# A change to a kernel

A Trainium2 kernel in raw Bass. Each change is traced through the code before it is run; then its result is given, and at the end why.

## The inputs

From the reference program:

~~~python
D_MODEL = 1024
BATCH = 1
SEQ = 256
DEPTH = 2
EPS = 1e-6
PLE_DIM = 256
N_BRANCHES = 4
CONV_CH = 512
CONV_K = 31
SSM_HEADS = 8
SSM_HEAD_DIM = 64
SSM_INNER = SSM_HEADS * SSM_HEAD_DIM
SSM_GROUPS = 2
SSM_STATE = 64
SSM_CONV = 5
SSM_CONV_CH = SSM_INNER + 2 * SSM_GROUPS * SSM_STATE
SSM_CHUNK = 128
ATT_PATTERNS = ((128, 1), (512, 4), (2048, 16))
ATT_GROUPS = len(ATT_PATTERNS)
ATT_HEADS = 8
ATT_HEAD_DIM = 64
ATT_WIDTH = ATT_HEADS * ATT_HEAD_DIM
REL_BUCKETS = 32
REL_MAX_DIST = 1024
FNET_GROUPS = 4
FNET_GROUP_DIM = 128
FNET_WIDTH = FNET_GROUPS * FNET_GROUP_DIM
FFN_DIM = 2816
N_EXPERTS = 8
TOP_K = 2
EXPERT_DIM = 3584
ATT_IN_COLS = 3 * ATT_GROUPS * ATT_WIDTH
CONV_IN_COLS = 2 * CONV_CH
SSM_IN_COLS = SSM_INNER + SSM_CONV_CH + 2 * SSM_HEADS
FNET_IN_COLS = FNET_WIDTH
OFF_CONV = ATT_IN_COLS
OFF_SSM = OFF_CONV + CONV_IN_COLS
OFF_FNET = OFF_SSM + SSM_IN_COLS
IN_COLS = OFF_FNET + FNET_IN_COLS
kernel_name = 'hybrid_parallel_mixer_encoder'
~~~

The reference program's inputs, by name, type and shape:

~~~text
x: float32 [1, 256, 1024]
p: float32 [2, 1, 256, 256]
rel_bias: float32 [32, 24]
norm_mix: float32 [2, 1024]
w_in: float32 [2, 1024, 7440]
conv_dw: float32 [2, 31, 512]
conv_dw_b: float32 [2, 512]
conv_ln_g: float32 [2, 512]
conv_ln_b: float32 [2, 512]
conv_out: float32 [2, 512, 1024]
ssm_conv_w: float32 [2, 5, 768]
ssm_conv_b: float32 [2, 768]
ssm_a_log: float32 [2, 2, 8]
ssm_dt_bias: float32 [2, 2, 8]
ssm_d: float32 [2, 8]
ssm_norm: float32 [2, 512]
ssm_out: float32 [2, 512, 1024]
attn_out: float32 [2, 512, 1024]
fnet_out: float32 [2, 512, 1024]
w_gate: float32 [2, 4, 1024, 1024]
b_gate: float32 [2, 4, 1024]
w_out: float32 [2, 1024, 1024]
norm_ffn: float32 [2, 1024]
ffn_w1: float32 [1, 1024, 2816]
ffn_w3: float32 [1, 1024, 2816]
ffn_w2: float32 [1, 2816, 1024]
moe_router: float32 [1, 1024, 8]
moe_w1: float32 [1, 8, 1024, 3584]
moe_w3: float32 [1, 8, 1024, 3584]
moe_w2: float32 [1, 8, 3584, 1024]
ple_gate: float32 [2, 1024, 1024]
ple_proj: float32 [2, 256, 1024]
final_norm: float32 [1024]
~~~

## The kernel

This version passes the check below. Parts that the changes do not touch are left out, as marked.

~~~python
from contextlib import ExitStack
import math
import numpy as np
import concourse.bass as bass
from concourse import mybir
F32 = mybir.dt.float32
F32R = mybir.dt.float32r
I32 = mybir.dt.int32
U32 = mybir.dt.uint32
ACT = mybir.ActivationFunctionType
ALU = mybir.AluOpType
AX_X = mybir.AxisListType.X
P = 128
D_MODEL = 1024
SEQ = 256
# ... lines 16 to 19 left out
CONV_CH, CONV_K = 512, 31
SSM_HEADS, SSM_HEAD_DIM, SSM_GROUPS, SSM_STATE, SSM_CONV = 8, 64, 2, 64, 5
SSM_INNER = SSM_HEADS * SSM_HEAD_DIM
SSM_CONV_CH = SSM_INNER + 2 * SSM_GROUPS * SSM_STATE
ATT_PATTERNS = ((128, 1), (512, 4), (2048, 16))
ATT_GROUPS, ATT_HEADS, ATT_HEAD_DIM = 3, 8, 64
# ... lines 26 to 37 left out
CT = CONV_CH // P
XT = SSM_CONV_CH // P
DT = 2 * SSM_HEADS
PAD = CONV_K // 2
SPAD = SSM_CONV // 2
HALF = SEQ
BLK = 2048
RING = 6
COLS = BLK // KT
# ... lines 47 to 56 left out
UNIT = BLK // 2
SLOTS = 6
# ... lines 59 to 63 left out
assert DENSE_UNITS % SLOTS == 0 and PASS_UNITS % SLOTS == 0
assert MIX_BLOCKS <= MIX_ROUNDS * RING and PLE_BLOCKS < RING and 3 * EXP_CHUNKS % RING == 0
_PARAMS = (("b_gate", N_BRANCHES * KT),
           ("conv_dw", CONV_K * CT), ("conv_b", CT), ("ln_g", CT), ("ln_b", CT),
           ("ssm_w", SSM_CONV * XT), ("ssm_b", XT), ("ssm_norm", CT),
# ... lines 69 to 86 left out
N_PROJ = 59
DTC = 20
SSM_HC = 7
SSM_YC = 6
RC_EXP, RC_MASK = 6, 13
T_XBC, T_Z, T_DT, T_FN, T_V = 8, 14, 18, 19, 23
T_Q = T_V + 12
# ... lines 94 to 101 stand in the diff
GK = ATT_GROUPS * SEQ
def trunk_program(nc, x, wm, wd, we, wp, pk_in, cst_in, onehot, relb, out):
    ctx = ExitStack()
    with ctx:
        def sb(name, shape, dt=F32):
            return ctx.enter_context(nc.sbuf_tensor(name, shape, dt))
        def sem(name):
            return ctx.enter_context(nc.semaphore(name))
        scratch = nc.dram_tensor("bias_rows", [ATT_HEADS, ATT_GROUPS, 2 * SEQ], F32)
        with nc.sbuf_tensor("ring", [P, RING, BLK], F32) as ring:
            pass
        ring_lo = sb("ring_lo", [P, RING, BLK], F32R)
# ... lines 114 to 120 left out
        xbcp = sb("xbcp", [P, XT, SEQ + 2 * SPAD])
        glu = sb("glu", [P, CT, SEQ + 2 * PAD])
# ... lines 123 to 130 left out
        glu_a = msb("glu_a", [P, 2, 2, SEQ])
        glu_s = msb("glu_s", [P, 2, 2, SEQ])
        qk = msb("qk", [P, 2 * ATT_GROUPS, HP, SEQ])
        cvfa = msb("cvfa", [P, 2 * CT * SEQ])
# ... lines 135 to 147 left out
        bias0 = msb("bias0", [P, TT, GK])
        xbc = msb("xbc", [P, XT, SEQ])
        ybr = msb("ybr", [P, N_BRANCHES * CT, SEQ])
# ... lines 151 to 155 left out
        cv = view(cvfa[:, :], 0, [CT, SEQ], "p (c t) -> p c t", c=CT)
        fa = view(cvfa[:, :], CT * SEQ, [2, TT, 2 * P], "p (a t c) -> p a t c", a=2, t=TT)
        cvx = view(glu_a[:, :, :, :], 0, [CT, SEQ], "p (c t) -> p c t", c=CT)
        ys = view(glu_s[:, :, :, :], 0, [TT, SSM_INNER], "p (t c) -> p t c", t=TT)
        ysq = view(dg[:, :, :], 0, [SSM_INNER], "p c -> p c")
        fu = ybr[:, 0:CT, :]
        z = view(ybr[:, :, :], 2 * CT * SEQ, [TT, SSM_INNER], "p (t c) -> p t c", t=TT)
        xs = view(ybr[:, :, :], 3 * CT * SEQ, [TT, SSM_INNER], "p (t c) -> p t c", t=TT)
# ... lines 164 to 170 left out
        whi = sb("whi", [P, SLOTS, UNIT], F32R)
        wlo = sb("wlo", [P, SLOTS, UNIT], F32R)
# ... lines 173 to 196 left out
        def par(name, i=0, n=1):
            return pk[:, AT[name] + i:AT[name] + i + n]
# ... lines 199 to 207 left out
        s_relW = sem("bias_rows_written")
        s_pk = sem("params_loaded")
# ... lines 210 to 218 left out
        s_pf = sem("proj_tile_copied")
        s_glu = sem("glu_ready")
        s_cvw = sem("conv_chain")
# ... lines 222 to 261 left out
        s_br = sem("branch_tile_ready")
        s_sg = sem("gate_ready")
        s_bt = sem("gated_tile")
        s_mz = sem("mix_zeroed")
        s_bm = sem("mix_tile_ready")
        s_wo = sem("w_out_tile_ready")
# ... lines 268 to 275 stand in the diff
        s_il = sem("late_input_lo")
        s_lbh = sem("late_branch_hi")
        s_lbl = sem("late_branch_lo")
        s_xh = sem("ffn_input_hi")
        s_xl = sem("ffn_input_lo")
        s_wh = sem("weight_unit_hi")
# ... lines 282 to 308 left out
        s_step = sem("pool_step")
        def wait_block(eng, r, j):
            eng.wait_ge(s_loaded[j % RING], (r + (j // RING + 1)) * 16)
        def load_block(eng, j, src, used=None):
            if used is not None:
                eng.wait_ge(*used)
            eng.dma_start(ring[:, j % RING, :], src).then_inc(s_loaded[j % RING], 16)
        def skip_block(eng, j, used):
            if used is not None:
                eng.wait_ge(*used)
            eng.sem_inc(s_loaded[j % RING], 16)
        def mixer_used(l, j):
            if j < PROJ_BLOCKS:
                return s_pj, l * N_PROJ + (2 * j + 2 + (1 if j >= 9 else 0))
            if j < MIX_BLOCKS - LATE_BLOCKS:
                b, k = divmod(j - PROJ_BLOCKS, BRANCH_BLOCKS)
# ... lines 325 to 334 left out
        def tile_w(j, half):
            return [ring[:, j % RING, k * COLS + half * P:k * COLS + half * P + P] for k in range(KT)]
        block = ctx.enter_context(nc.Block())
        @block.sync
        def _(sp):
# ... lines 340 to 342 left out
            sp.dma_start(pk[:, :], pk_in[0]).then_inc(s_pk, 16)
# ... lines 344 to 398 left out
        def _(pe):
            def chain(dst, lhs, rhs):
                for k, (a, b) in enumerate(zip(lhs, rhs)):
                    m = pe.matmul(dst, a, b, start=k == 0, stop=k == len(lhs) - 1)
# ... lines 403 to 409 left out
            def project(l):
                base = l * N_PROJ
                def room(t):
                    if t >= 4:
                        pe.wait_ge(s_pf, base + (t - 3))
                def weights(j, k, lo, n):
                    at = (k % 4) * COLS + lo
                    return (whi[:, (2 * j + k // 4) % SLOTS, at:at + n],
                            ring_lo[:, j % RING, k * COLS + lo:k * COLS + lo + n])
# ... lines 419 to 428 stand in the diff
                    m.then_inc(s_pj, 1)
                def feature_major(j, t):
                    for half in range(2):
                        room(t + half)
                        product(bank((t + half) % 4, 0, SEQ), j,
                                lambda k: (weights(j, k, half * P, P), (xn_high(k), xlo[:, k, :])), half == 0)
                def token_major(j, t):
                    for tt in range(TT):
                        room(t + tt)
                        sl = slice(tt * P, tt * P + P)
# ... lines 439 to 449 left out
                pe.wait_ge(s_pk, l * 16 + 16)
                for tt in range(TT):
                    m = chain(bank(t % 4, tt * DT, DT), [xn[:, k, tt * P:tt * P + P] for k in range(KT)],
                              [par("w_dt", k * DT, DT) for k in range(KT)])
# ... lines 454 to 463 left out
            def query_key(l, i, t):
# ... lines 465 to 467 left out
                pe.wait_ge(s_pf, l * N_PROJ + i * 12 + (T_Q + t - 3))
                chain(bank(4 + t % 4, 0, SEQ), tile_w(j, t % 2),
                      [xn[:, k, :] for k in range(KT)]).then_inc(s_pj, 1)
            def fnet(l):
                pe.wait_ge(s_pf, l * N_PROJ + T_Q)
# ... lines 473 to 489 left out
            def conv_norm(l, second):
                if second:
                    pe.wait_ge(s_lnc, l * 5 + 2)
                else:
                    pe.wait_ge(s_cvw, l * (CT * CONV_K) + CT * CONV_K)
                chain(bank(7, second * SEQ, SEQ), [con("ones")] * CT, [cv[:, t, :] for t in range(CT)]).then_inc(s_lns, 1)
            def x_token_major(l):
                pe.wait_ge(s_xa, l * XT + XT)
                pe.wait_ge(s_f1c, l * FNET_GROUPS + FNET_GROUPS)
                for tt in range(TT):
                    for c in range(CT):
                        m = pe.transpose(bank(4 + tt, c * P, P), xbc[:, c, tt * P:tt * P + P], con("ident"))
                    m.then_inc(s_xt, 1)
            def ssm_prep(l):
                pe.wait_ge(s_f2c, l * FNET_GROUPS + FNET_GROUPS)
                for g in range(SSM_GROUPS):
# ... lines 506 to 508 left out
                    for tt in range(TT):
                        m = pe.matmul(bank(6 + g, tt * SEQ, SEQ), xbc[lo:lo + SSM_STATE, CT, tt * P:tt * P + P],
                                      xbc[lo:lo + SSM_STATE, CT + 1, :], start=True, stop=True)
                    m.then_inc(s_bc, 1)
            def ssm_heads(l):
                with pe.Fori(0, 2) as i:
                    pe.wait_ge(s_pf, l * N_PROJ + T_Q)
# ... lines 516 to 534 left out
            def ssm_out(l):
                pe.wait_ge(s_yc, l * SSM_YC + SSM_YC)
                pe.wait_ge(s_pf, l * N_PROJ + N_PROJ)
# ... lines 538 to 542 left out
            def branch_tile(l, b, m_):
# ... lines 544 to 551 left out
                col = (m_ % 4) * P
# ... lines 553 to 556 left out
            def pair(l, i, half):
# ... lines 558 to 598 left out
            def attention(l):
                with pe.Fori(0, HB) as i:
                    pe.wait_ge(s_ybs, l + 1)
                    pe.wait_ge(s_yc, l * SSM_YC + 1)
                    pe.wait_ge(s_lna, l * (CT + 1) + (CT + 1))
# ... lines 604 to 617 left out
            def branches(l):
                with pe.Fori(HB, N_BRANCHES) as b:
                    units = l * LATE_UNITS + b * BRANCH_UNITS + (-HB * BRANCH_UNITS)
                    for m_ in range(KT):
# ... lines 622 to 626 left out
                        for u in range(2):
                            pe.wait_ge(s_tl, units + (first + u + 1))
                            for k in range(4 * u, 4 * u + 4):
                                if k % 2 == 0:
                                    pe.wait_ge(s_il, l * KT + (k // 2 + 1))
                                col = (k % 4) * COLS + (m_ % 2) * P
# ... lines 633 to 636 left out
                        for c in range(CT):
                            at = m_ // 4 * 6 + 2 + c // 2
                            pe.wait_ge(s_tl, units + (at + 1))
                            col = (c % 2) * 512 + (m_ % 4) * P
# ... lines 641 to 643 left out
            def mix_out(l):
                pe.wait_ge(s_bm, (l + 1) * (N_BRANCHES * KT) + 2)
                units = l * LATE_UNITS + HB * BRANCH_UNITS
                for m_ in range(KT):
                    if m_ >= 4:
                        pe.wait_ge(s_hr, l * (2 * KT) + (m_ - 3))
                    for u in range(2):
                        unit = m_ // 2 * 2 + u
                        pe.wait_ge(s_tl, units + (unit + 1))
                        for k in range(4 * u, 4 * u + 4):
                            if k % 2 == 0:
                                pe.wait_ge(s_il, l * KT + (4 + k // 2 + 1))
                            col = (k % 4) * COLS + (m_ % 2) * P
# ... lines 657 to 663 left out
            def dense():
                def up(c, slot, units):
                    if c is not None:
                        pe.wait_ge(s_hm, c)
                    for u in range(4):
                        pe.wait_ge(s_wl, units + (u + 1))
                        for k in (2 * u, 2 * u + 1):
                            if slot == 0 and c is None and k % 2 == 0:
                                pe.wait_ge(s_xl, u + 1)
                            for t in range(4):
                                col = (k % 2) * 512 + t * P
# ... lines 675 to 716 left out
            def experts(passes):
# ... lines 718 to 728 left out
                def up_unit(cc, u, slot, units):
                    pe.wait_ge(s_wl, units + (u + 1))
                    for k in (2 * u, 2 * u + 1):
                        col = (k % 2) * 512
# ... lines 733 to 748 left out
                with pe.Fori(0, n_p) as q:
                    c0 = q * EXP_CHUNKS + DENSE_CHUNKS
                    u0 = q * PASS_UNITS + (DENSE_UNITS + FIRST_UNITS)
                    def step(k, cc, between=None):
# ... lines 753 to 772 left out
                        for half in range(2):
                            pe.wait_ge(s_wl, units + (5 + half))
                            for col in range(0, D_MODEL, 512):
                                m = three(bank(4 + col // 512), both(hhi, hlo, slice(None), cc % 2, half, slice(0, P)),
                                          both(whi, wlo, slice(None), 2 + half, slice(col, col + 512)),
# ... lines 778 to 802 left out
            def ple(l, passes):
# ... lines 804 to 807 left out
                for m_ in range(KT):
# ... lines 809 to 812 left out
                    chain(bank(2 * (m_ % 2), 0, SEQ), [ring[:, 4, c * D_MODEL + m_ * P:c * D_MODEL + m_ * P + P]
                                                      for c in range(PLE_DIM // P)],
                          [par("p", c * SEQ, SEQ) for c in range(PLE_DIM // P)])
                    m = chain(bank(2 * (m_ % 2) + 1, 0, SEQ), tile_w(m_ // 2, m_ % 2), [h[:, k, :] for k in range(KT)])
                    m.then_inc(s_pl, 1)
            pe.sem_inc(s_pl, KT)
            pe.sem_inc(s_wu, SLOTS)
            pe.sem_inc(s_r, 2)
            pe.sem_inc(s_s, 1)
# ... lines 822 to 825 left out
                              relb_sb[:, g * ATT_HEADS:(g + 1) * ATT_HEADS],
                              onehot_sb[:, g, :], start=True, stop=True)
            m.then_inc(s_relT, 1)
            pe.wait_ge(s_cst, 16)
            for j in range(KT):
                norm_sum(0, j)
# ... lines 832 to 839 stand in the diff
                ssm_out(l)
                attention(l)
                branches(l)
                mix_out(l)
                pe.reg_mov(passes, 0)
                with pe.If(l < 1):
# ... lines 846 to 853 left out
        def _(act):
# ... lines 855 to 862 left out
            def project(l):
                base = l * N_PROJ
                def tile(t, dst, func=ACT.Copy, rows=(0, SEQ)):
                    act.wait_ge(s_pj, base + (t + 1))
                    act.activation(dst, bank(t % 4, *rows), func).then_inc(s_pf, 1)
                def early_highs(j):
                    if j < EARLY_BLOCKS:
# ... lines 870 to 872 left out
                        for u in range(2):
                            act.activation(whi[:, (2 * j + u) % SLOTS, :], ring[:, j % RING, u * UNIT:u * UNIT + UNIT],
                                           ACT.Copy).then_inc(s_eh, 1)
# ... lines 876 to 882 left out
                act.wait_ge(s_pk, l * 16 + 16)
                for pair in range(2):
                    for c in range(2):
                        tile(4 * pair + c, glu_a[:, pair, c, :])
                    early_highs(2 * pair + 3)
                    for c in range(2):
                        tile(4 * pair + 2 + c, glu_s[:, pair, c, :], ACT.Sigmoid)
                    early_highs(2 * pair + 4)
                for c in range(XT):
# ... lines 892 to 894 left out
                act.wait_ge(s_relW, 16)
                for j in range(2):
                    for tt in range(TT):
                        tile(T_Z + 2 * j + tt, z[:, tt, j * COLS:(j + 1) * COLS], ACT.Silu)
                    early_highs(10 + j)
                tile(T_DT, dts[:, 0, :], rows=(0, TT * DT))
                for g in range(FNET_GROUPS):
                    tile(T_FN + g, fu[:, g, :])
# ... lines 903 to 909 stand in the diff
                        tile(T_V + 2 * j + tt, v[:, tt, j * COLS:(j + 1) * COLS])
                    early_highs(14 + j)
            def dt_exps(l):
                act.wait_ge(s_dtc, l * DTC + 3)
                act.activation(dts[:, 3, :], dts[:, 2, :], ACT.Exp).then_inc(s_dta, 1)
                act.activation(a_neg[:, :], par("a_log", 0, DT), ACT.Exp).then_inc(s_dta, 1)
# ... lines 916 to 925 left out
            def fnet_tokens(l, g):
                act.wait_ge(s_f2, l * FNET_GROUPS + (g + 1))
                act.activation(ybr[:, FNET * CT + g, :], bank(6 if g % 2 == 0 else 3, 0, SEQ),
                               ACT.Copy).then_inc(s_f2c, 1)
            def ssm(l):
                for c in range(XT):
                    act.wait_ge(s_xc, l * (XT * SSM_CONV) + (c + 1) * SSM_CONV)
                    act.activation(xbc[:, c, :], xbc[:, c, :], ACT.Silu).then_inc(s_xa, 1)
            def conv_norm(l):
# ... lines 935 to 937 left out
                for c in range(CT):
                    act.activation(ybr[:, CONV * CT + c, :], cvx[:, c, :], ACT.Silu, bias=par("ln_b", c),
                                   scale=par("ln_g", c)).then_inc(s_lna, 1)
            def ssm_heads(l):
# ... lines 942 to 944 left out
                with act.Fori(0, 2) as i:
                    def query_key(t):
                        act.wait_ge(s_pj, l * N_PROJ + i * 12 + (T_Q + t + 1))
                        act.activation(qk[:, bass.ds(i * ATT_GROUPS + t // HP, 1), t % HP, :], bank(4 + t % 4, 0, SEQ),
                                       ACT.Copy).then_inc(s_pf, 1)
# ... lines 950 to 962 left out
                for c in range(CT):
                    m = act.activation(ybr[:, SSM * CT + c, :], bank(4 + c // 2, (c % 2) * SEQ, SEQ), ACT.Copy,
                                       scale=par("ssm_norm", c))
                m.then_inc(s_ybs, 1)
                act.wait_ge(s_lna, l * (CT + 1) + (CT + 1))
# ... lines 968 to 974 left out
            def pair(l, i, half):
# ... lines 976 to 997 left out
            def attention(l):
                with act.Fori(0, HB) as i:
                    for half in range(2):
                        pair(l, i, half)
# ... lines 1002 to 1007 left out
            def late_high(u, r, j):
                act.wait_ge(s_loaded[j % RING], (r + (j // RING + 1)) * 16)
                lo = u % 2 * UNIT
                act.activation(whi[:, u % SLOTS, :], ring[:, j % RING, lo:lo + UNIT], ACT.Copy).then_inc(s_th, 1)
# ... lines 1012 to 1018 left out
            def branches(l):
                free_after = (2, 2, 4, 4, 4, 4, 6, 6, 8, 8, 8, 8)
                with act.Fori(HB, N_BRANCHES) as b:
                    done = l * (N_BRANCHES * KT) + b * KT
                    def highs_of(first, n):
                        for u in range(first, first + n):
                            act.wait_ge(s_br, done + (free_after[u - SLOTS] if u >= SLOTS else free_after[u + SLOTS] - KT))
# ... lines 1026 to 1028 left out
                    act.activation(hhi[:, :, :, :].rearrange("p a b t -> p (a b) t"),
                                   ybr[:, bass.ds(b * CT, CT), :], ACT.Copy).then_inc(s_lbh, 1)
# ... lines 1031 to 1044 left out
            def high(units, first, u, r, j):
# ... lines 1046 to 1049 left out
                act.activation(whi[:, slot, :], ring[:, j % RING, lo:lo + UNIT], ACT.Copy).then_inc(s_wh, 1)
# ... lines 1051 to 1053 left out
            def dense():
# ... lines 1055 to 1058 left out
                def chunk(c, par_, n, units, r, j, first=False):
                    act.wait_ge(s_wu, (4 if first else c * 6 + 2) + SLOTS)
# ... lines 1061 to 1085 left out
            def experts():
# ... lines 1087 to 1093 left out
                def sums(n):
                    act.wait_ge(s_wu, n * PASS_UNITS + (DENSE_UNITS + FIRST_UNITS + SLOTS))
# ... lines 1096 to 1100 left out
                with act.Fori(0, n_p) as q:
# ... lines 1102 to 1104 left out
                    def chunk(k, cc, j, rr):
                        act.wait_ge(s_wu, u0 + (SLOTS if cc == 0 else k * 6 + (SLOTS - 2)))
# ... lines 1107 to 1142 left out
            act.dma_start(scratch.ap(), rows_sb).then_inc(s_relW, 16)
            with act.Fori(0, DEPTH) as l:
# ... lines 1145 to 1160 left out
                with act.If(l < DEPTH - 1):
                    act.dma_start(pk[:, :], pk_in[DEPTH - 1]).then_inc(s_pk, 16)
            norm_root(2 * DEPTH)
        @block.vector
        def _(dve):
            def gain(k, j):
                return cst[:, bass.ds(k * KT + (CAT["gains"] + j), 1)]
            def norm(k):
                dve.wait_ge(s_ms, k + 1)
                dve.tensor_scalar(rms_t[:, 0, :], bank(7, 0, SEQ), 1.0 / D_MODEL, EPS, ALU.mult,
                                  ALU.add).then_inc(s_var, 1)
                dve.wait_ge(s_sd, k + 1)
                dve.reciprocal(rstd[:, :], rms_t[:, 1, :]).then_inc(s_rs, 1)
                dve.wait_ge(s_rs, k + 1)
                for j in range(KT):
# ... lines 1176 to 1184 stand in the diff
                    dve.tensor_tensor(xlo[:, 2 * k:2 * k + 2, :], xn[:, 2 * k:2 * k + 2, :],
# ... lines 1186 to 1209 stand in the diff
                        if tap == 0:
                            i = dve.tensor_scalar(xbc[:, c, :], xbcp[:, c, 0:SEQ], col, par("ssm_b", c), ALU.mult, ALU.add)
                        else:
                            dve.wait_ge(s_xc, n + (c * SSM_CONV + tap))
                            i = dve.scalar_tensor_tensor(out=xbc[:, c, :], in0=xbcp[:, c, tap:tap + SEQ], scalar=col,
                                                         in1=xbc[:, c, :], op0=ALU.mult, op1=ALU.add)
                        i.then_inc(s_xc, 1)
            def time_steps(l):
                dve.wait_ge(s_pf, l * N_PROJ + (T_DT + 1))
# ... lines 1219 to 1225 left out
                bias_t = par("dt_bias", 0, DT)
                for tt in range(TT):
                    i = dve.tensor_tensor(raw[:, tt, :], raw[:, tt, :], bias_t, ALU.add)
# ... lines 1229 to 1236 left out
                link(dve.tensor_scalar(dts[:, 4, :], dts[:, 3, :], 2.0, None, ALU.add))
# ... lines 1238 to 1241 left out
                for c in range(15, 1, -2):
                    link(dve.scalar_tensor_tensor(out=dts[:, 1, :], in0=dts[:, 1, :], scalar=1.0 / c,
                                                  in1=dts[:, 7, :], op0=ALU.add, op1=ALU.mult))
                link(dve.scalar_tensor_tensor(out=dts[:, 1, :], in0=dts[:, 1, :], scalar=1.0, in1=dts[:, 6, :],
                                              op0=ALU.add, op1=ALU.mult))
                link(dve.tensor_scalar(dts[:, 2, :], dts[:, 0, :], 0.0, None, ALU.max))
                dt_flat = dt_[:, :, :].rearrange("p t d -> p (t d)")
                link(dve.scalar_tensor_tensor(out=dt_flat, in0=dts[:, 1, :], scalar=2.0, in1=dts[:, 2, :],
                                              op0=ALU.mult, op1=ALU.add))
                dve.wait_ge(s_dta, l * 2 + 2)
                for tt in range(TT):
                    i = dve.scalar_tensor_tensor(out=dta[:, tt, :], in0=dt_[:, tt, :], scalar=-1.0, in1=a_neg[:, :],
                                                 op0=ALU.mult, op1=ALU.mult)
# ... lines 1255 to 1263 stand in the diff
                    i = dve.scalar_tensor_tensor(out=cvx[:, c, :], in0=bank(7, 0, SEQ), scalar=-1.0 / CONV_CH,
                                                 in1=cv[:, c, :], op0=ALU.mult, op1=ALU.add)
                i.then_inc(s_lnc, 1)
                dve.wait_ge(s_lnc, l * 5 + 1)
                dve.tensor_tensor(cv[:, :, :], cvx[:, :, :], cvx[:, :, :], ALU.mult).then_inc(s_lnc, 1)
                dve.wait_ge(s_lns, l * 2 + 2)
                dve.tensor_scalar(rms_t[:, 0, :], bank(7, SEQ, SEQ), 1.0 / CONV_CH, EPS, ALU.mult,
                                  ALU.add).then_inc(s_lnc, 1)
                dve.wait_ge(s_lna, l * (CT + 1) + 1)
                dve.reciprocal(rstd[:, :], rms_t[:, 1, :]).then_inc(s_lnc, 1)
                dve.wait_ge(s_lnc, l * 5 + 4)
                for c in range(CT):
                    i = dve.tensor_tensor(cvx[:, c, :], cvx[:, c, :], rstd[:, :], ALU.mult)
                i.then_inc(s_lnc, 1)
            def ssm_scores(l):
                for g in range(SSM_GROUPS):
                    dve.wait_ge(s_bc, l * 2 + (g + 1))
                    src = bank(6 + g)
                    dve.tensor_tensor(sc[:, g, 0, :], src[:, 0:P], con("upto"), ALU.mult)
                    dve.tensor_copy(sc[:, g, 1, :], src[:, P:2 * P])
                    dve.tensor_tensor(sc[:, g, 2, :], src[:, 3 * P:4 * P], con("upto"), ALU.mult)
                    dve.tensor_tensor(sc[:, g, 3, :], src[:, 0:P], con("from"), ALU.mult)
                    dve.tensor_copy(sc[:, g, 4, :], src[:, 2 * P:3 * P])
                    dve.tensor_tensor(sc[:, g, 5, :], src[:, 3 * P:4 * P], con("from"), ALU.mult).then_inc(s_sc, 1)
            def ssm_heads(l):
                with dve.Fori(0, SSM_HEADS // SSM_GROUPS) as hh:
# ... lines 1290 to 1292 left out
                    for g in range(SSM_GROUPS):
                        c0 = (n + g) * SSM_HC
                        dve.wait_ge(s_r, n + (g + 3))
                        for part in range(4):
                            dve.tensor_tensor_reduce(dg[:, part, :], bank(g, part * P, P), con("ident"), -1.0, 0.0, ALU.mult,
                                                     ALU.add, nb[:, g, part:part + 1]).then_inc(s_hc, 1)
                        dve.wait_ge(s_hc, c0 + 4)
                        dve.tensor_tensor(nb[:, g, 4:5], bank(g, P - 1, 1), nb[:, g, 0:1], ALU.add).then_inc(s_hc, 1)
                        dve.tensor_tensor(nb[:, g, 5:6], bank(g, 3 * P, 1), nb[:, g, 3:4], ALU.add).then_inc(s_hc, 1)
                        dve.wait_ge(s_hc, c0 + 6)
                        for b, (row, col) in enumerate(((0, 0), (1, 4), (1, 1), (2, 2), (2, 5), (3, 3))):
                            i = dve.tensor_scalar(ex[:, g, b, :], bank(g, row * P, P), nb[:, g, col:col + 1], 0.0,
                                                  ALU.add, ALU.min)
# ... lines 1306 to 1319 left out
            def head_y(l, hh, n, g):
                dve.wait_ge(s_y, n + (g + 1))
                for tt in range(TT):
                    i = dve.scalar_tensor_tensor(out=ys[:, tt, bass.ds(hh * 64 + g * 256, 64)],
                                                 in0=xs[:, tt, bass.ds(hh * 64 + g * 256, 64)],
                                                 scalar=pk[:, bass.ds(hh + (AT["ssm_d"] + g * 4), 1)],
                                                 in1=bank(2 + g, tt * 64, 64), op0=ALU.mult, op1=ALU.add)
                i.then_inc(s_yh, 1)
            def ssm_out(l):
# ... lines 1329 to 1332 left out
                for tt in range(TT):
                    if tt:
                        dve.wait_ge(s_yc, c0 + 1 + tt)
                    dve.tensor_tensor_reduce(ysq[:, :], ys[:, tt, :], ys[:, tt, :], 1.0, 0.0, ALU.mult, ALU.add,
                                             yst[:, tt:tt + 1]).then_inc(s_yc, 1)
                dve.wait_ge(s_yc, c0 + 3)
                dve.tensor_scalar(yst[:, 2:4], yst[:, 0:2], 1.0 / SSM_INNER, EPS, ALU.mult, ALU.add).then_inc(s_yc, 1)
# ... lines 1340 to 1345 left out
            def gated(l, b, m_, first_bank=6, banks=2):
# ... lines 1347 to 1350 left out
                dve.tensor_tensor(mix[:, m_, :], mix[:, m_, :], gt[:, m_ % 2, :], ALU.add).then_inc(s_bm, 1)
            def pair(l, i, half):
                n = l * UNITS + i * 8 + 4 * half
                def biased(u):
# ... lines 1355 to 1359 left out
                    dve.scalar_tensor_tensor(out=sa[:, u % 2, :], in0=bank(4, 0, GK),
                                             scalar=float(ATT_HEAD_DIM) ** -0.5, in1=bias[u // TT][:, u % TT, :],
                                             op0=ALU.mult, op1=ALU.add).then_inc(s_sb, 1)
# ... lines 1363 to 1399 left out
            def late_low(units, u, j):
                dve.wait_ge(s_th, units + (u + 1))
                lo = u % 2 * UNIT
                dve.tensor_tensor(wlo[:, u % SLOTS, :], ring[:, j % RING, lo:lo + UNIT], whi[:, u % SLOTS, :],
                                  ALU.subtract).then_inc(s_tl, 1)
            def input_low(l, first, src):
                for k in range(4):
                    dve.wait_ge(s_ih, l * KT + (first + k + 1))
                    dve.tensor_tensor(xlo[:, 2 * k:2 * k + 2, :], src[:, 2 * k:2 * k + 2, :], xhi[:, 2 * k:2 * k + 2, :],
                                      ALU.subtract).then_inc(s_il, 1)
            def branches(l):
# ... lines 1411 to 1413 left out
                with dve.Fori(HB, N_BRANCHES) as b:
# ... lines 1415 to 1419 left out
                    dve.tensor_tensor(hlo[:, :, :, :].rearrange("p a b t -> p (a b) t"),
                                      ybr[:, bass.ds(b * CT, CT), :],
                                      hhi[:, :, :, :].rearrange("p a b t -> p (a b) t"), ALU.subtract).then_inc(s_lbl, 1)
# ... lines 1423 to 1432 left out
            def mix_out(l):
                for m_ in range(KT):
                    dve.wait_ge(s_wo, l * KT + (m_ + 1))
                    dve.tensor_tensor(h[:, m_, :], h[:, m_, :], bank(m_ % 4, 0, SEQ), ALU.add).then_inc(s_hr, 1)
            def low(units, first, u, r, j):
# ... lines 1438 to 1440 left out
                dve.tensor_tensor(wlo[:, slot, :], ring[:, j % RING, lo:lo + UNIT], whi[:, slot, :],
                                  ALU.subtract).then_inc(s_wl, 1)
# ... lines 1443 to 1445 left out
            def dense():
                for k in range(4):
                    dve.wait_ge(s_xh, k + 1)
                    dve.tensor_tensor(xlo[:, 2 * k:2 * k + 2, :], xn[:, 2 * k:2 * k + 2, :], xhi[:, 2 * k:2 * k + 2, :],
                                      ALU.subtract).then_inc(s_xl, 1)
                lows(0, 0, 8, 0)
                def chunk(c, par_, n, units, j, first=False):
# ... lines 1453 to 1461 left out
                    dve.tensor_tensor(hlo[:, par_, :, :], hid[:, :, :], hhi[:, par_, :, :],
                                      ALU.subtract).then_inc(s_hl, 1)
# ... lines 1464 to 1472 left out
                dve.wait_ge(s_wu, DENSE_UNITS + SLOTS)
# ... lines 1474 to 1476 left out
            def route():
# ... lines 1478 to 1498 left out
                link(dve.tensor_scalar(rt[:, :, 2:3], rt[:, :, 1:2], 1.0, None, ALU.add))
                link(dve.reciprocal(rt[:, :, 3:4], rt[:, :, 2:3]))
                link(dve.tensor_tensor(rt[:, :, 4:5], rt[:, :, 3:4], rt[:, :, 1:2], ALU.mult))
                for tt in range(TT):
                    link(dve.tensor_scalar(comb[:, tt, 0:N_EXPERTS], oh[:, tt, 0, :], rt[:, tt, 3:4], None, ALU.mult))
                    link(dve.scalar_tensor_tensor(out=comb[:, tt, 0:N_EXPERTS], in0=oh[:, tt, 1, :], scalar=rt[:, tt, 4:5],
                                                  in1=comb[:, tt, 0:N_EXPERTS], op0=ALU.mult, op1=ALU.add))
# ... lines 1506 to 1512 left out
                link(dve.tensor_scalar(first, bank(5, 0, TT * N_EXPERTS).rearrange("p (t e) -> p t e", t=TT),
                                       1.0, None, ALU.add))
                link(dve.tensor_tensor(first, first, msk[:, :, :], ALU.mult))
                link(dve.tensor_scalar(first, first, -1.0, None, ALU.add))
                link(dve.tensor_scalar(pos[:, :, N_EXPERTS:MAX_PASSES], first, -float(P), None, ALU.add))
                link(dve.tensor_reduce(cnt[:, 0:1], bank(5, 2 * N_EXPERTS, N_EXPERTS), AX_X, ALU.max))
                link(dve.tensor_scalar(cnt[:, 1:2], cnt[:, 0:1], float(P), float(N_EXPERTS), ALU.is_gt, ALU.mult))
                link(dve.tensor_scalar(cnt[:, 1:2], cnt[:, 1:2], float(N_EXPERTS), None, ALU.add))
                dve.tensor_copy(passes_sb[:, :], cnt[:, 1:2]).then_inc(s_rr, 1)
                dve.wait_ge(s_rr, 1)
            def experts():
# ... lines 1524 to 1532 left out
                def tokens(n):
                    for j in range(2):
                        dve.wait_ge(s_xgc, n * 2 + (j + 1))
                        dve.tensor_tensor(xlo[:, 4 * j:4 * j + 4, 0:P], bank(6 + j).rearrange("p (c t) -> p c t", c=4),
                                          xhi[:, 4 * j:4 * j + 4, 0:P], ALU.subtract).then_inc(s_xl, 1)
                def add(n, m_):
# ... lines 1539 to 1541 left out
                    dve.tensor_tensor(h[:, m_, :], h[:, m_, :], bank(6 + m_ % 2, 0, SEQ), ALU.add).then_inc(s_ea, 1)
# ... lines 1543 to 1545 left out
                with dve.Fori(0, n_p) as q:
                    c0 = q * EXP_CHUNKS + DENSE_CHUNKS
                    u0 = q * PASS_UNITS + (DENSE_UNITS + FIRST_UNITS)
                    def chunk(k, cc, j):
# ... lines 1550 to 1552 left out
                        for m_ in {1: (0, 1, 2, 3), 2: (6, 7)}.get(k if k is cc else None, ()):
                            add(q, m_)
                        dve.wait_ge(s_hh, c0 + k + 1)
                        dve.tensor_tensor(hlo[:, cc % 2, :, 0:P], bank(2 + cc % 2, 0, SEQ).rearrange(
                            "p (h t) -> p h t", h=2), hhi[:, cc % 2, :, 0:P], ALU.subtract).then_inc(s_hl, 1)
# ... lines 1558 to 1560 left out
                        for u in range(2, 6):
                            low(u0 + (k * 6 + 4), 2, u, 0, j + u // 2)
                            if k is cc and k == 1 and u in (3, 4):
                                add(q, u + 1)
# ... lines 1565 to 1573 left out
                for m_ in range(KT):
                    add(n_p, m_)
                dve.memset(cnt[:, 3:4], 0.0).then_inc(s_h, 1)
            def ple(l):
# ... lines 1578 to 1583 left out
                for m_ in range(KT):
                    dve.tensor_tensor(h[:, m_, :], h[:, m_, :], mix[:, m_, :], ALU.add).then_inc(s_hr, 1)
            dve.sem_inc(s_bm, 2)
            dve.sem_inc(s_ea, 2)
            dve.wait_ge(s_zero, 2)
            dve.wait_ge(s_cst, 16)
            with dve.Fori(0, DEPTH) as l:
# ... lines 1591 to 1600 stand in the diff
                ssm_out(l)
                attention(l)
                branches(l)
                mix_out(l)
                norm(l * 2 + 1)
                with dve.If(l < 1):
# ... lines 1607 to 1613 left out
        def _(pool):
            for t in (glu, xbcp):
                pad = PAD if t is glu else SPAD
# ... lines 1617 to 1619 left out
            pool.wait_ge(s_relW, 16)
            pool.wait_ge(s_cst, 16)
            def load_bias(l, i, slot):
                for tt in range(TT):
                    src = bass.AP(tensor=scratch.ap().tensor,
                                  offset=(i * 2 + slot) * (ATT_GROUPS * 2 * SEQ) + tt * P,
                                  ap=[[1, P], [2 * SEQ, ATT_GROUPS], [1, SEQ]])
# ... lines 1627 to 1646 stand in the diff
                    pool.wait_ge(s_dtc, l * DTC + DTC)
                    n = l * SSM_HEADS + hh * 2
                    for g in range(SSM_GROUPS):
                        pool.wait_ge(s_r, n + (g + 1))
                        for d in range(2):
                            for tt in range(TT):
                                col = dta[:, tt, bass.ds(hh + (d * SSM_HEADS + g * 4), 1)]
                                k = pool.tensor_tensor(ua[:, g, 2 * d + tt, :], con("upto" if d == 0 else "from"),
                                                       col.to_broadcast([P, P]), ALU.mult)
                        k.then_inc(s_ua, 1)
                pool.wait_ge(s_lns, l * 2 + 2)
                pool.sem_inc(s_step, 1)
                load_bias(l, 0, 1)
                with pool.Fori(0, HP) as i:
                    pool.wait_ge(s_pf, l * N_PROJ + N_PROJ)
# ... lines 1662 to 1664 left out
                    for which in range(2):
                        src = qk[:, which * ATT_GROUPS:(which + 1) * ATT_GROUPS, bass.ds(i, 1), :]
                        dst = qkp[:, which, :, :].rearrange("p g (o t) -> p g o t", o=1)
                        pool.tensor_copy(dst[:, :, :, ::-1] if which == 0 else dst, src).then_inc(s_qkp, 1)
                    with pool.If(i < HP - 1):
                        for slot in range(2):
                            pool.wait_ge(s_sb, n + (2 * slot + 2))
                            pool.sem_inc(s_step, 1)
# ... lines 1673 to 1680 left out
    up = np.stack([_cols(w, 0, f).reshape(-1, P, KT, COLS) for w in (w1, w3)], axis=3)
    return up.reshape(-1, P, 2, BLK).transpose(0, 2, 1, 3), _rows(w2)
def _dense_blocks(w1, w3, w2):
    up, down = _swiglu_blocks(w1, w3, w2)
# ... lines 1685 to 1687 left out
    up = [u for p in parts for u in p[0]]
    down = [d for p in parts for d in p[1]]
    return np.concatenate(up[0:2] + [b for c in range(len(up)) for b in (down[c][None], up[(c + 2) % len(up)])])
def _mixer_blocks(w_in, w_gate, branch_out, w_out):
    c = OFF_CONV
    conv = [_cols(w_in, c + o, c + o + COLS) for o in (0, CONV_CH, COLS, CONV_CH + COLS)]
    xbc = OFF_SSM + SSM_INNER
    parts = conv + [_cols(w_in, xbc, OFF_DT), _cols(w_in, OFF_SSM, xbc),
# ... lines 1696 to 1715 left out
             "before": t[:, None] < t[None], "ones": np.ones((P, P)), "slots": np.tile(t, (P, 1)),
# ... lines 1717 to 1732 left out
def kernel(x, p, rel_bias, norm_mix, w_in, conv_dw, conv_dw_b, conv_ln_g, conv_ln_b, conv_out, ssm_conv_w,
# ... lines 1734 to 1781 left out
~~~

## The check

Each version is built for the chip and then run in the instruction-level simulator with its race detector on. The run must end, and the outputs must be finite and agree with the reference within bounds. A version can fail by a data race, a semaphore race, a deadlock, NaN or inf, wrong values, a read of memory that it has not written, or a refusal by the build. The simulator fills memory that was never written with NaN and refuses most reads of bytes that still belong to an earlier tile.

## Change 1, to the kernel above

~~~diff
--- before.py
+++ after.py
@@ -94,8 +94,6 @@
 HB = N_BRANCHES // 2
 LATE_BLOCKS = HB * BRANCH_BLOCKS + 4
 EARLY_BLOCKS = 17
-EARLY_DVE = (EARLY_BLOCKS + 1) // 2
-EARLY_POOL = [(j, u) for j in range(EARLY_BLOCKS) for u in range(2) if u or j % 2]
 BRANCH_UNITS, LATE_UNITS = 2 * BRANCH_BLOCKS, 2 * LATE_BLOCKS
 UNITS = ATT_HEADS * TT
 HP = ATT_HEADS // 2
@@ -268,8 +266,7 @@
         s_th = sem("late_unit_hi")
         s_tl = sem("late_unit_lo")
         s_eh = sem("early_unit_hi")
-        s_ed = sem("early_unit_lo_vector")
-        s_ep = sem("early_unit_lo_gpsimd")
+        s_ed = sem("early_unit_lo")
         s_eih = sem("early_input_hi")
         s_eil = sem("early_input_lo")
         s_ih = sem("late_input_hi")
@@ -419,10 +416,7 @@
                 def product(dst, j, operands, first):
                     for k in range(KT):
                         if first and k % 4 == 0:
-                            if (j, k // 4) in EARLY_POOL:
-                                pe.wait_ge(s_ep, l * len(EARLY_POOL) + (EARLY_POOL.index((j, k // 4)) + 1))
-                            else:
-                                pe.wait_ge(s_ed, l * EARLY_DVE + (j // 2 + 1))
+                            pe.wait_ge(s_ed, l * (2 * EARLY_BLOCKS) + (2 * j + k // 4 + 1))
                         if first and j == 0 and k % 2 == 0:
                             pe.wait_ge(s_eil, l * 4 + (k // 2 + 1))
                         m = three(dst, *operands(k), k == 0, k == KT - 1)
@@ -832,8 +826,8 @@
             with pe.Fori(0, DEPTH) as l:
                 project(l)
                 fnet(l)
+                x_token_major(l)
                 conv_norm(l, 0)
-                x_token_major(l)
                 conv_norm(l, 1)
                 ssm_prep(l)
                 ssm_heads(l)
@@ -903,7 +897,7 @@
                     if g % 2:
                         early_highs(12 + g // 2)
                 for j in range(6):
-                    if j == 4:
+                    if j == 0:
                         ssm(l)
                         dt_exps(l)
                     for tt in range(TT):
@@ -1176,9 +1170,15 @@
                     dve.scalar_tensor_tensor(out=xn[:, j, :], in0=h[:, j, :], scalar=gain(k, j), in1=rstd[:, :],
                                              op0=ALU.mult, op1=ALU.mult).then_inc(s_xn, 1)
             def early_low(l, j):
-                dve.wait_ge(s_eh, l * (2 * EARLY_BLOCKS) + (2 * j + 1))
-                dve.tensor_tensor(ring_lo[:, j % RING, 0:UNIT], ring[:, j % RING, 0:UNIT], whi[:, 2 * j % SLOTS, :],
-                                  ALU.subtract).then_inc(s_ed, 1)
+                for u in range(2):
+                    dve.wait_ge(s_eh, l * (2 * EARLY_BLOCKS) + (2 * j + u + 1))
+                    cols = slice(u * UNIT, u * UNIT + UNIT)
+                    dve.tensor_tensor(ring_lo[:, j % RING, cols], ring[:, j % RING, cols],
+                                      whi[:, (2 * j + u) % SLOTS, :], ALU.subtract).then_inc(s_ed, 1)
+            def glu_pair(l, pair):
+                dve.wait_ge(s_pf, l * N_PROJ + (4 * pair + 4))
+                dve.tensor_tensor(glu[:, 2 * pair:2 * pair + 2, PAD:PAD + SEQ], glu_a[:, pair, :, :],
+                                  glu_s[:, pair, :, :], ALU.mult).then_inc(s_glu, 1)
             def early(l):
                 for k in range(4):
                     dve.wait_ge(s_eih, l * 4 + (k + 1))
@@ -1186,24 +1186,30 @@
                                       (hhi if k < 2 else hlo)[:, k % 2, :, :], ALU.subtract).then_inc(s_eil, 1)
                     if k == 0:
                         early_low(l, 0)
-                early_low(l, 2)
-                early_low(l, 4)
-            def depthwise(l, dst, src, taps, w, b, tiles, s, n):
-                for tap in range(taps):
-                    if tap in (5, 10, 15, 20, 25):
-                        early_low(l, 4 + 2 * (tap // 5))
-                    for c in range(tiles):
-                        col = par(w, tap * tiles + c)
-                        if tap == 0:
-                            i = dve.tensor_scalar(dst[:, c, :], src[:, c, 0:SEQ], col, par(b, c), ALU.mult, ALU.add)
-                        else:
-                            dve.wait_ge(s, n + ((tap - 1) * tiles + c + 1))
-                            i = dve.scalar_tensor_tensor(out=dst[:, c, :], in0=src[:, c, tap:tap + SEQ], scalar=col,
-                                                         in1=dst[:, c, :], op0=ALU.mult, op1=ALU.add)
-                        i.then_inc(s, 1)
-            def ssm_conv(l):
+                for j in range(1, 5):
+                    early_low(l, j)
+                dve.wait_ge(s_pk, l * 16 + 16)
+                glu_pair(l, 0)
+                early_low(l, 5)
+                early_low(l, 6)
+                glu_pair(l, 1)
+            def conv(l, first, last):
+                n = l * (CT * CONV_K)
+                for op in range(first, last):
+                    tap, c = divmod(op, CT)
+                    if tap < 2:
+                        dve.wait_ge(s_glu, l * 2 + 2)
+                    col = par("conv_dw", op)
+                    if tap == 0:
+                        i = dve.tensor_scalar(cv[:, c, :], glu[:, c, 0:SEQ], col, par("conv_b", c), ALU.mult, ALU.add)
+                    else:
+                        dve.wait_ge(s_cvw, n + (op - CT + 1))
+                        i = dve.scalar_tensor_tensor(out=cv[:, c, :], in0=glu[:, c, tap:tap + SEQ], scalar=col,
+                                                     in1=cv[:, c, :], op0=ALU.mult, op1=ALU.add)
+                    i.then_inc(s_cvw, 1)
+            def ssm_conv(l, first, last):
                 n = l * (XT * SSM_CONV)
-                for c in range(XT):
+                for c in range(first, last):
                     dve.wait_ge(s_pf, l * N_PROJ + (T_XBC + c + 1))
                     for tap in range(SSM_CONV):
                         col = par("ssm_w", tap * XT + c)
@@ -1255,9 +1261,6 @@
                     i.then_inc(s_dtc, 1)
                     done += 1
                 assert done == DTC, done
-            def conv(l):
-                dve.wait_ge(s_glu, l * 2 + 2)
-                depthwise(l, cv, glu, CONV_K, "conv_dw", "conv_b", CT, s_cvw, l * (CT * CONV_K))
             def conv_norm(l):
                 dve.wait_ge(s_lns, l * 2 + 1)
                 for c in range(CT):
@@ -1591,10 +1594,21 @@
                 norm(l * 2)
                 dve.wait_ge(s_pk, l * 16 + 16)
                 early(l)
-                conv(l)
-                early_low(l, 16)
-                ssm_conv(l)
+                early_low(l, 7)
+                conv(l, 0, 8)
+                early_low(l, 8)
+                conv(l, 8, 16)
+                for j in range(3):
+                    early_low(l, 9 + j)
+                    ssm_conv(l, 2 * j, 2 * j + 2)
+                early_low(l, 12)
+                conv(l, 16, 24)
+                early_low(l, 13)
                 time_steps(l)
+                for j in range(14, EARLY_BLOCKS):
+                    early_low(l, j)
+                    conv(l, 8 * j - 88, 8 * j - 80)
+                conv(l, 8 * EARLY_BLOCKS - 88, CT * CONV_K)
                 conv_norm(l)
                 ssm_scores(l)
                 ssm_heads(l)
@@ -1627,20 +1641,9 @@
                     dst = bias[slot][:, tt, :].rearrange("p (g k) -> p g k", g=ATT_GROUPS)
                     pool.dma_start(dst, src).then_inc(s_bia[slot], 16)
             with pool.Fori(0, DEPTH) as l:
-                def early_lows(first, last):
-                    for j, u in EARLY_POOL:
-                        if first <= j < last:
-                            pool.wait_ge(s_eh, l * (2 * EARLY_BLOCKS) + (2 * j + u + 1))
-                            cols = slice(u * UNIT, u * UNIT + UNIT)
-                            pool.tensor_tensor(ring_lo[:, j % RING, cols], ring[:, j % RING, cols],
-                                               whi[:, (2 * j + u) % SLOTS, :], ALU.subtract).then_inc(s_ep, 1)
-                for pair in range(2):
-                    early_lows(3 * pair, 3 * pair + 3)
-                    pool.wait_ge(s_pf, l * N_PROJ + (4 * pair + 4))
-                    pool.tensor_tensor(glu[:, 2 * pair:2 * pair + 2, PAD:PAD + SEQ], glu_a[:, pair, :, :],
-                                       glu_s[:, pair, :, :], ALU.mult).then_inc(s_glu, 1)
+                pool.wait_ge(s_glu, l * 2 + 1)
+                pool.sem_inc(s_step, 1)
                 load_bias(l, 0, 0)
-                early_lows(6, EARLY_BLOCKS)
                 pool.wait_ge(s_pj, l * N_PROJ + T_Q)
                 pool.sem_inc(s_step, 1)
                 with pool.Fori(0, SSM_HEADS // SSM_GROUPS) as hh:
~~~

### Trace

1. Hunks in order.
- Constants: `EARLY_DVE` and `EARLY_POOL` are removed.
- Semaphores: `s_ep` is removed; `s_ed` now counts every early low half.
- PE `product`: one wait on `s_ed`, at `l * (2 * EARLY_BLOCKS) + (2 * j + k // 4 + 1)`.
- PE layer order: `x_token_major` (banks 4, 5) moves ahead of `conv_norm(l, 0)` (bank 7).
- ACT: `ssm(l)` and `dt_exps(l)` move from V index 4 to 0.
- DVE helpers: `early_low` does both halves, `glu_pair` is new, and `conv` and `ssm_conv` take ranges.
- DVE layer order: the convolutions, early lows and `time_steps` are interleaved.
- Pool: the early lows and GLU products go; `load_bias(l, 0, 0)` waits on `s_glu`.

2. The `s_ed` count. DVE calls `early_low` for j = 0; 1..4; 5, 6; 7; 8; 9..11; 12; 13; 14..16: all 17 blocks, ascending. Each gives two increments, so a layer adds 34 = 2·17. PE asks for 1 and 2 at j=0, 17 and 18 at j=8, and 33 and 34 at j=16; layer 1 starts from 34. DVE alone increments, in halves order u=0, u=1. The value met is therefore exactly the half wanted.

3. Bytes of one low. `ring` leaves its context before `ring_lo` of the same shape is allocated. Whether the two share bytes rests on the allocator. If they do, the subtraction is elementwise in place: same slot, same `cols`, same 4-byte size. ACT must have read the half first, which `dve.wait_ge(s_eh, ... + (2 * j + u + 1))` orders. If they do not share, nothing is lost. The `whi` slot `(2 * j + u) % SLOTS` matches PE's `(2 * j + k // 4) % SLOTS`: j=8 gives slots 4 and 5 in both.

4. Reuse of slots. Does an early low overwrite a ring slot that PE still reads? Block j shares its ring slot with j-6. Its load passes through `mixer_used`, for which `s_pj` must show block j-6 multiplied. The low follows `s_eh`, which follows the load. PE's product waited for both halves, so DVE's reads are behind that `s_pj` too. The `whi` reuse wait in `early_highs` is among lines left out and the diff does not alter it.

5. Can the new DVE order deadlock against ACT and PE in the first blocks? ACT does tiles 0,1, highs 3, tiles 2,3, highs 4, tiles 4,5, highs 5, tiles 6,7, highs 6. DVE does lows 0..4, then waits `s_pf` ≥ 4. PE needs lows 0 and 1 for tiles 0..3, and these come first. Highs 3 reuse slots 0,1 of block 0, free after tiles 0,1; highs 4 reuse those of block 1. Lows 3 and 4 can thus finish before `glu_pair(l, 0)`. Lows 5 and 6 need highs issued around tiles 4..7, whose blocks 2 and 3 already have lows. Then `glu_pair(l, 1)` waits for 8, the count after tile 7. No cycle.

6. Middle blocks. xbc tiles 8..13 are blocks 4..6, whose lows precede. Highs 7..9 sit in the left-out part of the xbc loop. The z tiles are blocks 7 and 8; `early_highs(10 + j)` follows them, needing lows 7 and 8, and DVE gives those before low 10. The fnet blocks 9 and 10 precede highs 12 and 13, and lows 9 and 10 precede low 12. `ssm_conv(l, 0, 2)` waits for `s_pf` 9 and 10, long reached by then. It closes.

7. Does the earlier `ssm(l)` stall ACT for ever? It comes after highs 13. It needs `s_xc` 30; the three calls cover c = 0..5, five taps each, 30 increments. DVE reaches the last after low 11, which needs only highs 11. `dt_exps` then needs `s_dtc` at 3. DVE passes low 12, `conv(l, 16, 24)` and low 13, whose highs ACT issued already, and enters `time_steps`, needing tile T_DT (`s_pf` 19), also issued. `time_steps` needs `s_dta` 2, which `dt_exps` supplies. ACT goes on to the V tiles, blocks 11..16, with highs 14..16 after blocks 11..13. DVE's lows 14..16 follow `time_steps`, while PE already has lows 11..13. Had low 14 preceded `time_steps`, there would have been a cycle; it does not.

8. The depthwise ranges: 0..8, 8..16, 16..24, then for j=14,15,16: 24..32, 32..40, 40..48; `8 * EARLY_BLOCKS - 88` = 48, so 48..124. All 124 once, in order. Op 4 waits for 1, the end of op 0; op 123 waits for 120, the end of op 119, the same tile's previous tap. The column `op` equals tap·4+c, as in the removed code. `xbc` keeps its own chain on `s_xc`. Interleaving changes neither count.

9. Who writes `glu` before the read? `glu_pair` writes the interior, after `s_pf` shows both the `glu_a` and `glu_s` tiles. Pool zeroes the pads and DVE waits `s_zero`. Issue order alone would not suffice: the Trainium skill warns in its VectorE page that a same-engine read-after-write needs a semaphore. Taps 0 and 1 wait `s_glu` at `l * 2 + 2`; later taps are behind that wait on the same queue. In layer 1 the old `glu` reads ended before PE's `s_cvw` 124 and the `s_lns` that DVE waited for. `cvx` later overwrites `glu_a`, after that same observed `s_glu`. Both operands are full-partition SBUF tensors starting at partition 0, legal for VectorE.

10. Pool. The removed waits went with removed reads. `load_bias(l, 0, 0)` now follows the first GLU product, `l * 2 + 1`. For layer 1 DVE is past its layer-0 attention and both norms, so its reads of `bias0` are behind. The product also waited for ACT's tile 3, itself behind PE's tile 3, so those queues' older work on memory `msb` may share is behind too. The actual `msb` placement is left out. The extra `s_step` increment: no printed line waits on `s_step`. The head loop keeps its `s_pj` T_Q, `s_dtc` and `s_r` waits.

11. PE order. `x_token_major` waits `s_xa` 6 and `s_f1c` 4, the latter for the old users of banks 4 and 5; neither depends on `conv_norm`. `s_xa` comes from ACT ahead of the V tiles, and `fnet` has already waited for `s_pf` T_Q. `conv_norm(l, 0)` keeps its `s_cvw` wait and bank 7. The writes into 4, 5 and 7 keep their own guards. Copies out of banks 4 and 5 are left out, but they become ready sooner, not later.

12. Arithmetic. Subtraction and GLU multiplication move from Pool to DVE with the same formulas. Tap order per channel is unchanged, so no different result is expected. Removed names `EARLY_POOL`, `EARLY_DVE` and `s_ep` are gone from every changed printed use.

13. Weighing. The riskiest new access is the conv reading `glu` just written on the same engine; `dve.wait_ge(s_glu, l * 2 + 2)` closes it. The riskiest cycle, ACT in `dt_exps` against DVE, is closed by low 13 being the last before `time_steps(l)`. What remains is aliasing among left-out views. The forecast is that the version passes.

Verdict before the run: it passes the check (chance of passing: 88 in 100).

### Result

The version passed the check. It also gave the right result on a Trainium2 chip.

## Why change 1 passed

A near version failed with a data race:

~~~text
RaceCondition: Single-core race (core 0)
WRITE(bias0) without proper synchronization with prior op WRITE(bias0) that updates bias_loaded0 to 112, but this WRITE only waited on bias_loaded0 >= 96. Both are SDMA packets (numbered per (queue, engine) ring, over the whole run, in the order their producers registered them): prior is packets on SWDGE queue 0 (qPoolDynamic) engines 0,1,2,3,4,5,6,7,8,9,10,11,12,13,14,15 (#12 on engine 0); current is packets on SWDGE queue 0 (qPoolDynamic) engines 0,1,2,3,4,5,6,7,8,9,10,11,12,13,14,15 (#16 on engine 0): same ring (engine 0), but no packet from #12 up to (not including) #16 carries DMB or WB,  [cut]
[cut]
~~~

From that version to this one:

~~~diff
--- before.py
+++ after.py
@@ -1642,5 +1642,6 @@
                     pool.dma_start(dst, src).then_inc(s_bia[slot], 16)
             with pool.Fori(0, DEPTH) as l:
-                pool.wait_ge(s_relW, 16)
+                pool.wait_ge(s_glu, l * 2 + 1)
+                pool.sem_inc(s_step, 1)
                 load_bias(l, 0, 0)
                 pool.wait_ge(s_pj, l * N_PROJ + T_Q)
~~~

The weakest place is `load_bias(l, 0, 0)` at the head of Pool's layer loop. Each call issues two DMAs into `bias0`, one per `tt`, each adding 16.

In the near version the only wait there was `pool.wait_ge(s_relW, 16)`. ACT's scratch store satisfies it once, so it says nothing about layer 0's bias loads. The message shows a `bias0` write ordered only after `bias_loaded0 >= 96`, beside an earlier one that takes it to 112. Likely these are layer 1's first load and a DMA of layer 0's last load: 96 is three loads of 32, known through the `s_sb` wait before the reload. Both ran on one Pool queue. The Trainium skill's DMA page states that the same engine or queue does not order two DMAs; the completion semaphore does.

Here `pool.wait_ge(s_glu, l * 2 + 1)` asks for 3 in layer 1. Layer 0 gives 2, so the third comes from layer 1's `glu_pair(l, 0)`, which DVE issues after its layer-0 attention, where `biased` reads `bias[u // TT]`. DVE's own wait for the bias data is among lines left out; the pass is consistent with it covering the last load. That carries the landed writes, and the finished reads, to Pool.

The trace in hindsight. The forecast was right. Step 10 decided it, quoting `l * 2 + 1` and noting that DVE is past its layer-0 attention. For `bias0` it argued only from DVE's reads; the near version's message is about two writes, a pair the trace did not name. Step 13 ranked the `glu` read and the `dt_exps` cycle as the riskiest instead.

Recounted: 34 early lows a layer, 124 convolution operations, 30 `s_xc` increments.

Steps 4, 10 and 11 leaned on left-out lines: the `whi` reuse wait, `msb` placement, and the users and copies of banks 4 and 5. The simulator pass settles these for the checker; the separate chip run gave the right result.

To carry over. When work moves off the engine that issues a DMA, check that a remaining wait, in the second layer too, still proves that the previous layer's last DMA into that buffer has landed; a wait met once at start-up does not.
